# A change to a kernel

A Trainium2 kernel in Tile. Each change is traced through the code before it is run; then its result is given, and at the end why.

## The inputs

From the reference program:

~~~python
D_MODEL = 1024
BATCH = 1
SEQ = 256
DEPTH = 1
N_MEM = 256
NORM_EPS = 1e-6
NEG_INF = -1e30
MIX_WIDTH = D_MODEL
MOBA_WIDTH = MIX_WIDTH // 2
RET_WIDTH = MIX_WIDTH - MOBA_WIDTH
MOBA_HEAD_DIM = 64
MOBA_HEADS = MOBA_WIDTH // MOBA_HEAD_DIM
MOBA_BLOCK = 256
MOBA_TOPK = 3
MOBA_Q_BLOCK = 32
ROPE_THETA = 500000.0
ROPE_DIM = MOBA_HEAD_DIM // 4
RET_HEADS = 4
RET_V_DIM = RET_WIDTH // RET_HEADS
RET_QK_DIM = RET_V_DIM // 2
RET_CHUNK = 128
RET_THETA = 10000.0
CROSS_HEADS = 4
CROSS_HEAD_DIM = D_MODEL // CROSS_HEADS
D_FF = -(-8 * D_MODEL // (3 * 256)) * 256
W_MQ = MOBA_WIDTH
W_MK = MOBA_WIDTH
W_MV = MOBA_WIDTH
W_RQ = RET_HEADS * RET_QK_DIM
W_RK = RET_HEADS * RET_QK_DIM
W_RV = RET_WIDTH
W_RG = RET_WIDTH
IN_PROJ_WIDTH = W_MQ + W_MK + W_MV + W_RQ + W_RK + W_RV + W_RG
kernel_name = "hymba_moba_retnet_sandwich_layer"
_drawn_inputs = setup_inputs
def setup_inputs(seed: int = 0) -> dict:
    key = jax.random.key(seed)
    ks = jax.random.split(key, 16)
    def w(k, shape, fan_in):
        return jax.random.normal(k, shape, jnp.float32) * (fan_in ** -0.5)
    def gain(k):
        return 1.0 + 0.05 * jax.random.normal(k, (DEPTH, D_MODEL), jnp.float32)
    return {
        "x": jax.random.normal(ks[0], (BATCH, SEQ, D_MODEL), jnp.float32),
        "mem": jax.random.normal(ks[1], (BATCH, N_MEM, D_MODEL), jnp.float32),
        "g_pre_mix": gain(ks[2]),
        "w_in": w(ks[3], (DEPTH, D_MODEL, IN_PROJ_WIDTH), D_MODEL),
        "w_out": w(ks[4], (DEPTH, MIX_WIDTH, D_MODEL), MIX_WIDTH),
        "g_post_mix": gain(ks[5]),
        "g_pre_cross": gain(ks[6]),
        "g_mem": gain(ks[7]),
        "w_cq": w(ks[8], (DEPTH, D_MODEL, D_MODEL), D_MODEL),
        "w_ckv": w(ks[9], (DEPTH, D_MODEL, 2 * D_MODEL), D_MODEL),
        "w_co": w(ks[10], (DEPTH, D_MODEL, D_MODEL), D_MODEL),
        "g_post_cross": gain(ks[11]),
        "g_pre_ffn": gain(ks[12]),
        "w_gate_up": w(ks[13], (DEPTH, D_MODEL, 2 * D_FF), D_MODEL),
        "w_down": w(ks[14], (DEPTH, D_FF, D_MODEL), D_FF),
        "g_post_ffn": gain(ks[15]),
    }
def setup_inputs(seed=0):
    import zlib
    import numpy as np
    out = dict(_drawn_inputs(seed))
    spreads = {}
    factors = {}
    for name, (base, spread) in spreads.items():
        noise = np.random.default_rng([zlib.crc32(name.encode()), seed]).standard_normal(out[name].shape)
        drawn = base * np.exp(spread * noise) if base else spread * noise
        out[name] = __import__('jax').numpy.asarray(drawn.astype(out[name].dtype))
    for name, factor in factors.items():
        out[name] = (out[name] * factor).astype(out[name].dtype)
    return out
~~~

## The kernel

This version passes the check below. Parts that the changes do not touch are left out, as marked.

~~~python
from contextlib import ExitStack
import concourse.bass as bass
import concourse.tile as tile
from concourse import mybir
from concourse._compat import with_exitstack
F32 = mybir.dt.float32
F32R = mybir.dt.float32r
BF16 = mybir.dt.bfloat16
AF = mybir.ActivationFunctionType
ALU = mybir.AluOpType
AX = mybir.AxisListType
P = 128
D = 1024
EPS = 1e-6
MOBA_HEADS = 8
RET_HEADS = 4
CROSS_HEADS = 4
RING = 9
RAW = 5
WAIT = {
    "cpb0": 1, "cpb1": 0, "cpv0": 7, "cpv1": 3, "cu0": 1, "cu1": 4, "ex_c0": 0, "ex_c1": 1, "ex_m00": 0,
    "ex_m10": 0, "ex_m11": 12, "f0_0": 9, "f0_1": 3, "g_add": 0, "g_row": 1, "g_silu": 1, "gate0": 2,
    "gate1": 7, "gp1": 7, "gp2": 4, "k_add": 0, "k_hl": 2, "lag": 2, "low": 6, "mq": 0, "mrow": 4, "ms": 21,
    "mst": 5, "nm_c0": 7, "nm_c1": 5, "nm_m00": 5, "nm_m10": 8, "nm_m11": 2, "pace": 58, "pv0": 2, "pv1": 3,
    "q_hl": 0, "ro0": 5, "ro1": 8, "rope_k0": 3, "rope_k1": 7, "rope_q0": 4, "rope_q1": 5, "rope_r0": 3,
    "rope_r1": 9, "rs": 1, "rsc": 12, "sc_c0": 0, "sc_c1": 1, "u0": 3, "u1": 3, "u2": 1, "u_add": 0, "u_hl": 2,
    "xa_cross0": 2, "xa_cross1": 2, "xa_mix0": 3, "xa_mix1": 5, "xd": 3, "xh_cross0": 0, "xh_cross1": 0,
    "xh_mix0": 0, "xh_mix1": 3, "xrow": 3, "xs": 12, "xw_cross0": 2, "xw_cross1": 2, "y0": 1, "y1": 1, "forms": 0, "fs0": 2, "fs1": 2, "xw_mix0": 2, "xw_mix1": 5,
}
WARM = 8
EARLY = 4
UNITS = (1, 2, 3, 4)
PRODUCTS = {
    "P1": ("A", "A11"), "P2": ("G", "A12"), "P5": ("C", "S1"), "P6": ("A", "S2"),
    "P3": ("C", "S4"), "P7": ("A", "S3"), "P4": ("A", "A22"),
}
C_ID, C_MASK, C_MCOS, C_MSIN, C_RCOS, C_RSIN, C_DEC, C_END = 0, 128, 256, 288, 320, 448, 576, 1600
@with_exitstack
def tile_hybrid_layer(
    ctx: ExitStack,
    tc: tile.TileContext,
    gx: bass.AP,
    memT: bass.AP,
# ... lines 44 to 49 left out
):
    nc = tc.nc
    ctx.enter_context(tc.manual_schedule())
    cpool = ctx.enter_context(tc.tile_pool(name="cpool", bufs=1))
    hlp = ctx.enter_context(tc.tile_pool(name="hlp", bufs=RING))
    rawp = ctx.enter_context(tc.tile_pool(name="rawp", bufs=RAW))
    stp = ctx.enter_context(tc.tile_pool(name="stp", bufs=1))
    t2k = ctx.enter_context(tc.tile_pool(name="t2k", bufs=7))
    p4 = ctx.enter_context(tc.tile_pool(name="p4", bufs=2))
    pt4 = ctx.enter_context(tc.tile_pool(name="pt4", bufs=3))
    actp = ctx.enter_context(tc.tile_pool(name="actp", bufs=1))
    sm = ctx.enter_context(tc.tile_pool(name="sm", bufs=12))
    psS = ctx.enter_context(tc.tile_pool(name="psS", bufs=4, space=bass.MemoryType.PSUM))
    psB = ctx.enter_context(tc.tile_pool(name="psB", bufs=3, space=bass.MemoryType.PSUM))
    psC = ctx.enter_context(tc.tile_pool(name="psC", bufs=1, space=bass.MemoryType.PSUM))
    def tok(t):
        return slice(t * P, (t + 1) * P)
    def tmp2k(name):
        return t2k.tile([P, 512], F32, tag="t2k", name=name)
    def small(name):
        return sm.tile([P, 8], F32, tag="sm", name=name)
    def accS(name):
        return psS.tile([P, 512], F32, tag="S", name=name)
    def accB(name):
        return psB.tile([P, 512], F32, tag="B", name=name)
    def accC(name):
        return psC.tile([P, 4, P], F32, tag="C", name=name)
    cst = cpool.tile([P, C_END], F32, tag="cst", name="cst")
    xg = cpool.tile([P, 288], F32, tag="xg", name="xg")
    gp = xg[:, 0:32].rearrange("p (g k) -> p g k", g=4)
    x_sb = cpool.tile([P, 2, D], F32, tag="x", name="x_sb")
    identb = cpool.tile([P, P], BF16, tag="identb", name="identb")
    maskb = cpool.tile([P, P], BF16, tag="maskb", name="maskb")
    junk = cpool.tile([P, D], BF16, tag="junk", name="junk")
    mhalf = cpool.tile([P, 8], F32, tag="mhalf", name="mhalf")
# ... lines 85 to 90 left out
    T = {}
    rstd = {}
    emitted = set()
    def need(*keys):
        missing = [k for k in keys if k not in emitted]
        assert not missing, missing
    def st_tile(name, tag):
        T[name] = stp.tile([P, 2, 8, 256], F32R, tag=tag, name=name)
        return T[name]
    raws, hls = {}, {}
    loads, preps = [], []
    raw_free = {"raw": RAW}
    raw_pools = {"raw": rawp, "p4": p4, "pt4": pt4}
    def load_next():
        while loads and any(raw_free.values()):
            tag = next(t for t in raw_free if raw_free[t])
            raw_free[tag] -= 1
            q = loads.pop(0)
            raws[q] = (raw_pools[tag].tile([P, D], F32, tag=tag, name=f"raw{q}"), tag)
            nc.sync.dma_start(raws[q][0], weights[q])
    def release(q):
        raw_free[raws.pop(q)[1]] += 1
        load_next()
    def split_raw(h, raw, parts=1):
        t = hlp.tile([P, 2, D], F32R, tag="hl", name=f"hl{h}")
        w = D // parts
        for i in range(parts):
            n = slice(i * w, (i + 1) * w)
            nc.scalar.activation(t[:, 0, n], raw[:, n], AF.Copy)
            nc.vector.tensor_tensor(out=t[:, 1, n], in0=raw[:, n], in1=t[:, 0, n].bitcast(F32), op=ALU.subtract)
        hls[h] = t
    def split_weight(h, parts=1):
        kind, q, add, more, frees = preps[h]
        raw = raws[q][0]
        split_raw(h, raw, parts)
        if more is not None:
            nc.gpsimd.dma_start(raw, weights[more], accum_op=ALU.add)
        if h + 1 < len(preps) and preps[h + 1][2] is not None:
            q, add = preps[h + 1][1:3]
            nc.vector.tensor_tensor(out=raws[q][0], in0=raws[q][0], in1=raws[add][0], op=ALU.add)
        for r in frees:
            release(r)
    def inv_rms(key, ss0, ss1=None, n=1):
        v = small(f"v_{key}")
        if ss1 is None:
            nc.vector.tensor_scalar(v[:, :n], ss0, EPS, None, op0=ALU.add)
        else:
            nc.vector.tensor_scalar(v[:, :n], ss0, ss1, EPS, op0=ALU.add, op1=ALU.add)
        r = cpool.tile([P, 8], F32, tag=f"r_{key}", name=f"r_{key}")
        nc.gpsimd.tensor_tensor(out=r[:, :n], in0=v[:, :n], in1=mhalf[:, :n], op=ALU.pow)
        rstd[key] = r
        return r
    def mean_square(dst, src, n):
        nc.scalar.activation(junk[:, :n], src, AF.Square, scale=1.0 / 32.0, accum_out=dst)
    def gain_split(name, g, src, k):
        dst, cols = T[name], slice(0, 256)
        emitted.update(((name, k, 0), (name, k, 1)))
        nc.scalar.activation(dst[:, 0, k, cols], src, AF.Copy, scale=gp[:, g, k:k + 1])
        nc.vector.scalar_tensor_tensor(dst[:, 1, k, cols], src, gp[:, g, k:k + 1], dst[:, 0, k, cols].bitcast(F32),
                                       op0=ALU.mult, op1=ALU.subtract)
    def split4(name, k0, t, c, n=4):
        dst = T[name]
        k = k0
        if name == "fT":
            dst, k0 = T[name][:, (k0 // 4) % 2], 0
        nc.scalar.activation(dst[:, 0, k0:k0 + n, tok(t)], c[:, :n, :], AF.Copy)
        nc.vector.tensor_tensor(out=dst[:, 1, k0:k0 + n, tok(t)], in0=c[:, :n, :],
                                in1=dst[:, 0, k0:k0 + n, tok(t)].bitcast(F32), op=ALU.subtract)
        emitted.update((name, k + j, t) for j in range(n))
    def evac(dst, acc, r):
        nc.scalar.activation(dst, acc, AF.Copy, scale=r)
    def row_rms(key):
        T[f"R_{key}"] = cpool.tile([P, 256], F32, tag="R", name=f"R_{key}")
        c = accC(f"c_R_{key}")
        for t in range(2):
            nc.tensor.transpose(c[:, t, :], rstd[f"{key}{t}"][:, 0:1].to_broadcast([P, P]), ident)
        nc.scalar.activation(T[f"R_{key}"], c[:, 0:2, :].rearrange("p t k -> p (t k)"), AF.Copy)
    active = []
    step_no = [0]
    resumed = [0]
    def spawn(gen, wait=0):
        active.append([step_no[0] + wait, gen])
    def run_side():
        for item in list(active):
            while item[0] <= step_no[0]:
                resumed[0] += 1
                try:
                    item[0] = step_no[0] + next(item[1])
                except StopIteration:
                    active.remove(item)
                    break
# ... lines 182 to 201 left out
    def softmax_unit(key, n, keys, scale, fill, row=None, finish=None):
# ... lines 203 to 209 left out
        p = p4.tile([P, D], F32, tag="p4", name=f"p_{key}")
# ... lines 211 to 228 left out
        if finish is None:
            pt = pt4.tile([P, 8, P], F32, tag="pt4", name=f"ptT_{key}")
# ... lines 231 to 242 left out
    def moba_unit(t, g):
        keys = P * (t + 1)
        n = D // keys
        hn = n // 2
        def fill(s):
            need(f"q{t}", *[f"k{u}" for u in range(t + 1)])
            for i in range(hn):
# ... lines 250 to 260 left out
    def moba_units():
        yield from moba_unit(0, 0)
        yield WAIT["u1"]
        yield from moba_unit(1, 0)
        yield WAIT["u2"]
        yield from moba_unit(1, 1)
# ... lines 267 to 336 left out
        on = tmp2k(f"on{t}")
# ... lines 338 to 342 left out
    def ret_gate(t, acc):
        sg = tmp2k(f"rsg{t}")
        nc.scalar.activation(sg, acc, AF.Silu, scale=rstd[f"x{t}"][:, 0:1])
        on = T[f"ron{t}"]
        nc.vector.tensor_tensor(out=on, in0=on, in1=sg, op=ALU.mult)
        yield WAIT[f"gate{t}"]
        c = accC(f"c_ro{t}")
        for j in range(4):
            nc.tensor.transpose(c[:, j, :], on[:, j * P:(j + 1) * P], ident)
        split4("mixT", 4, t, c)
    posts = {}
    def load_gpost(i, wait=0):
        if wait:
            yield wait
        g = cpool.tile([P, D], F32, tag="gpost", name=f"gpost{i}")
        nc.sync.dma_start(g, gpost[i:i + 1, :].to_broadcast([P, D]))
        T["gpost"] = g
        yield 0
    def post_half(stage, t, half, acc):
        key = f"{stage}{t}"
        if key not in posts:
            posts[key] = (small(f"ss_{key}"), [None, None])
        ss, cg = posts[key]
        mean_square(ss[:, half:half + 1], acc, 512)
        cg[half] = tmp2k(f"cg_{key}{half}")
        nc.vector.tensor_tensor(out=cg[half], in0=acc, in1=T["gpost"][:, half * 512:(half + 1) * 512], op=ALU.mult)
    def post_add(stage, t):
        ss, cg = posts.pop(f"{stage}{t}")
        r = inv_rms(f"p_{stage}{t}", ss[:, 0:1], ss[:, 1:2])
        for half in range(2):
            xs = x_sb[:, t, half * 512:(half + 1) * 512]
            nc.vector.scalar_tensor_tensor(xs, cg[half], r[:, 0:1], xs, op0=ALU.mult, op1=ALU.add)
    def post_and_pre(stage, t, g, dst_name, key):
# ... lines 376 to 381 left out
        dst = T[dst_name]
# ... lines 383 to 385 left out
        for half in range(2):
# ... lines 387 to 393 left out
            for j in range(4):
                k = half * 4 + j
                nc.vector.scalar_tensor_tensor(dst[:, 1, k, tok(t)], a[:, j * P:(j + 1) * P], gp[:, g, k:k + 1],
                                               dst[:, 0, k, tok(t)].bitcast(F32), op0=ALU.mult, op1=ALU.subtract)
                emitted.add((dst_name, k, t))
            if half == 0:
                yield WAIT[f"xh_{stage}{t}"]
    def ffn_tokens(t, dst):
        ys = []
        for half in range(2):
            n = slice(half * 512, (half + 1) * 512)
            y = tmp2k(f"y{t}{half}")
            nc.vector.scalar_tensor_tensor(y, x_sb[:, t, n], rstd[f"x2{t}"][:, 0:1], T["gpre"][:, n], op0=ALU.mult,
                                           op1=ALU.mult)
            ys.append(y)
        if t == 0:
            T["af"] = actp.tile([P, 2048], F32, tag="ret", name="af")
        af = T["af"].rearrange("p (f n) -> p f n", f=4)
        yield WAIT[f"y{t}"]
        for half in range(2):
            a = accS(f"xt_cross{t}{half}")
            for j in range(4):
                nc.tensor.transpose(a[:, j * P:(j + 1) * P], ys[half][:, j * P:(j + 1) * P], ident)
            src = a.rearrange("p (j k) -> p j k", j=4)
            ks = slice(4 * half, 4 * half + 4)
            hi_lo(dst[:, 0, ks, tok(t)], dst[:, 1, ks, tok(t)], src)
            emitted.update(("x2T", k, t) for k in range(4 * half, 4 * half + 4))
            nc.scalar.activation(af[:, 2 * t + half, :], a, AF.Copy)
            if half == 0:
                yield WAIT[f"xh_cross{t}"]
        if t == 1:
            raw_free["pt4"] = 3
            raw_free["p4"] = 2
            load_next()
            yield WAIT["forms"]
            T["sh"] = actp.tile([P, 4, 512], F32R, tag="kT", name="sh")
            T["sl"] = actp.tile([P, 4, 512], F32R, tag="qv", name="sl")
            s = [tmp2k(f"s{i}") for i in range(4)]
            for i, (o, a, b, op) in enumerate(((0, af[:, 2, :], af[:, 3, :], ALU.subtract),
                                               (1, s[0], af[:, 0, :], ALU.subtract),
                                               (2, af[:, 0, :], af[:, 2, :], ALU.subtract),
                                               (3, s[1], af[:, 1, :], ALU.add))):
                nc.vector.tensor_tensor(out=s[o], in0=a, in1=b, op=op)
                nc.scalar.activation(T["sh"][:, o, :], s[o], AF.Copy)
                if i % 2 == 1:
                    for o in (i - 1, i):
                        nc.vector.tensor_tensor(out=T["sl"][:, o, :], in0=s[o], in1=T["sh"][:, o, :].bitcast(F32),
                                                op=ALU.subtract)
                        emitted.add(f"S{o + 1}")
                    yield 1
    def token_form(form, k):
        if form[0] == "A":
            t, kk = int(form[1]) - 1, 4 * (int(form[2]) - 1) + k
            need(("x2T", kk, t))
            return T["x2T"][:, 0, kk, tok(t)], T["x2T"][:, 1, kk, tok(t)]
        need(form)
        o = int(form[1]) - 1
        return T["sh"][:, o, k * P:(k + 1) * P], T["sl"][:, o, k * P:(k + 1) * P]
    def tri(dst, a, b, start, stop):
        nc.tensor.matmul(dst, a[0], b[0], start=start, stop=False, skip_group_check=True)
        nc.tensor.matmul(dst, a[0], b[1], start=False, stop=False, skip_group_check=True)
        nc.tensor.matmul(dst, a[1], b[0], start=False, stop=stop, skip_group_check=True)
    def hi_lo(hi, lo, src):
        nc.scalar.activation(hi, src, AF.Copy)
        nc.vector.tensor_tensor(out=lo, in0=src, in1=hi.bitcast(F32), op=ALU.subtract)
    def half_tiles(name):
        return [pt4.tile([P, 4, 256], F32R, tag="pt4", name=f"{name}{i}") for i in range(2)]
    def cross_unit(t):
        def fill(s):
            qh, ql, kh, kl = T["cqh"], T["cql"], T["ckh"], T["ckl"]
            for h in range(4):
                for kk in range(2):
                    k = 2 * h + kk
                    tri(s[h // 2][:, (h % 2) * 256:(h % 2 + 1) * 256],
                        (qh[:, k, tok(t)], ql[k // 4][:, k % 4, tok(t)]), (kh[:, k, :], kl[:, k, :]), kk == 0, kk == 1)
                if h == 1:
                    yield WAIT[f"sc_c{t}"]
            emitted.add(f"cs{t}")
        def finish(b, src):
            if "pth" not in T:
                need("cs0", "cs1")
                T["pth"] = actp.tile([P, 8, 256], F32R, tag="ret", name="pth")
                T["ptl"] = half_tiles("ptl")
            hi_lo(T["pth"][:, 4 * b:4 * b + 4, tok(t)], T["ptl"][b][:, :, tok(t)], src)
            emitted.add(f"pc{t}{b}")
        return softmax_unit(f"c{t}", 4, 256, 0.0625, fill, rstd[f"x1{t}"], finish)
    def cross_pv(hp):
        need(f"pc0{hp}", f"pc1{hp}")
        for pair in range(2):
            a = accS(f"co{hp}{pair}").rearrange("p (j q) -> p j q", j=2)
            k0 = 4 * hp + 2 * pair
            h = k0 // 2
            for i in range(2):
                n = slice((k0 + i) * P, (k0 + i + 1) * P)
                for mb in range(2):
                    tri(a[:, i, :], (T["cvh"][:, mb, n], T["cvl"][:, mb, n]),
                        (T["pth"][:, 2 * h + mb, :], T["ptl"][hp][:, 2 * pair + mb, :]), mb == 0, mb == 1)
            hi_lo(T["oT"][:, 0, k0:k0 + 2, :], T["oT"][:, 1, k0:k0 + 2, :], a)
            emitted.update(("oT", k0 + i, t) for i in range(2) for t in range(2))
            if pair == 0:
                yield WAIT[f"cpb{hp}"]
    def ffn_mult(j, t, up, wait):
        f = T[f"sg{j}_{t}"]
        nc.vector.tensor_tensor(out=f, in0=up, in1=f, op=ALU.mult)
        yield wait
        c = accC(f"c_f{j}_{t}")
        for i in range(4):
            nc.tensor.transpose(c[:, i, :], f[:, i * P:(i + 1) * P], ident)
        split4("fT", 4 * j, t, c)
    def ffn_gate(j, t, acc):
        sg = tmp2k(f"sg{j}_{t}")
        nc.scalar.activation(sg, acc, AF.Silu)
        T[f"sg{j}_{t}"] = sg
    def product_done(j, prod):
        bank = T["bank"]
        if prod == "P1":
            T["p1"] = tmp2k(f"p1_{j}")
            nc.scalar.activation(T["p1"], bank["A"], AF.Copy)
        elif prod == "P2":
            yield 0
            p1 = T["p1"]
            nc.vector.tensor_tensor(out=p1, in0=bank["G"], in1=p1, op=ALU.add)
            yield 1
            nc.scalar.activation(p1, p1, AF.Silu)
            T[f"sg{j}_0"] = p1
        elif prod == "P5":
            T["p5"] = tmp2k(f"p5_{j}")
            nc.scalar.activation(T["p5"], bank["C"], AF.Copy)
        elif prod == "P6":
            T["u2"] = tmp2k(f"u2_{j}")
            nc.scalar.activation(T["u2"], bank["A"], AF.Copy)
        elif prod == "P3":
            u2 = T["u2"]
            nc.vector.tensor_tensor(out=u2, in0=bank["C"], in1=u2, op=ALU.subtract)
            yield from ffn_mult(j, 0, u2, WAIT["fs0"])
        elif prod == "P7":
            p5 = T["p5"]
            nc.vector.tensor_tensor(out=p5, in0=p5, in1=bank["A"], op=ALU.subtract)
        else:
            p5 = T["p5"]
            ffn_gate(j, 1, bank["A"])
            yield 1
            yield from ffn_mult(j, 1, p5, WAIT["fs1"])
    def ffn_gate_T(i, acc):
        buf = tmp2k(f"sg{i}")
        T[f"sg{i}"] = buf
        sg = buf[:, 0:256]
        nc.scalar.activation(sg, acc[:, 256:512], AF.Copy)
        yield WAIT["g_add"]
        nc.vector.tensor_tensor(out=sg, in0=acc[:, 0:256], in1=sg, op=ALU.add)
        yield WAIT["g_silu"]
        nc.scalar.activation(sg, sg, AF.Silu)
        emitted.add(f"sg{i}")
    def ffn_up_T(i, acc):
        buf = T.pop(f"sg{i}")
        f = buf[:, 256:512]
        nc.scalar.activation(f, acc[:, 256:512], AF.Copy)
        yield WAIT["u_add"]
        need(f"sg{i}")
        nc.vector.tensor_tensor(out=f, in0=acc[:, 0:256], in1=f, op=ALU.add)
        nc.vector.tensor_tensor(out=f, in0=f, in1=buf[:, 0:256], op=ALU.mult)
        yield WAIT["u_hl"]
        hi_lo(T["f5"][:, 0, i % 4, :], T["f5"][:, 1, i % 4, :], f)
        emitted.update(("fT", i, t) for t in range(2))
    def final(t, half):
        nc.sync.dma_start(out[tok(t), half * 512:(half + 1) * 512], x_sb[:, t, half * 512:(half + 1) * 512])
    def in_done(chunk, t, acc):
        if chunk == 0:
# ... lines 562 to 582 left out
    def out_done(c, t, acc):
        post_half("mix", t, c, acc)
        if c == 1:
            spawn(post_and_pre("mix", t, 1, "x1T", "x1"))
            if t == 1:
                spawn(load_gpost(1, WAIT["gp1"]))
    def k_done(i, acc):
        kf = tmp2k(f"kf{i}")[:, 0:256]
        nc.scalar.activation(kf, acc[:, 256:512], AF.Copy)
        yield WAIT["k_add"]
        nc.vector.tensor_tensor(out=kf, in0=acc[:, 0:256], in1=kf, op=ALU.add)
        nc.vector.tensor_tensor(out=kf, in0=kf, in1=T["R_mem"], op=ALU.mult)
        yield WAIT["k_hl"]
        hi_lo(T["ckh"][:, i, :], T["ckl"][:, i, :], kf)
    def cq_done(i, acc):
        qf = tmp2k(f"qf{i}")[:, 0:256]
        nc.scalar.activation(qf, acc[:, 256:512], AF.Copy)
        yield WAIT["k_add"]
        nc.vector.tensor_tensor(out=qf, in0=acc[:, 0:256], in1=qf, op=ALU.add)
        yield WAIT["k_hl"] if i < 7 else WAIT["q_hl"]
        hi_lo(T["cqh"][:, i, :], T["cql"][i // 4][:, i % 4, :], qf)
        emitted.add(f"cq{i}")
        if i == 7:
            need(*[f"cq{k}" for k in range(8)])
            for t in range(2):
                spawn(cross_unit(t), WAIT[f"cu{t}"])
    def v_done(c, t, acc):
        if "cvh" not in T:
            need("cs0", "cs1")
            T["cvh"] = actp.tile([P, 2, D], F32R, tag="kT", name="cvh")
            T["cvl"] = actp.tile([P, 2, D], F32R, tag="qv", name="cvl")
        n = slice(c * 512, (c + 1) * 512)
        r = rstd[f"mem{t}"][:, 0:1]
        evac(T["cvh"][:, t, n], acc, r)
        nc.vector.scalar_tensor_tensor(T["cvl"][:, t, n], acc, r, T["cvh"][:, t, n].bitcast(F32), op0=ALU.mult,
                                       op1=ALU.subtract)
        if t == 1:
            spawn(cross_pv(c), WAIT[f"cpv{c}"])
    def co_done(c, t, acc):
        post_half("cross", t, c, acc)
        if c == 1:
            spawn(post_and_pre("cross", t, 3, "x2T", "x2"))
            if t == 1:
                spawn(load_gpost(2, WAIT["gp2"]))
        elif t == 0:
            T["gpre"] = pt4.tile([P, D], F32, tag="pt4", name="gpre")
            nc.sync.dma_start(T["gpre"], gpost[3:4, :].to_broadcast([P, D]))
# ... lines 630 to 642 left out
    steps = []
    nq = [0]
    def plain_blocks(n):
        h = len(preps)
        for _ in range(n):
            preps.append(("plain", nq[0], None, None, (nq[0],)))
            loads.append(nq[0])
            nq[0] += 1
        return h
    def col_steps(order, tiles, done, st, skip=0):
        count, seen = {}, {}
        for c, _ in order:
            count[c] = count.get(c, 0) + 1
        base = plain_blocks(len(order))
        seqs = [(i, t) for ts in tiles for i in range(len(order)) for t in ts]
        for i, t in seqs:
            c, kp = order[i]
            s = seen.get((c, t), 0)
            seen[(c, t)] = s + 1
            if i < skip:
                continue
            steps.append(("col", base + i, t, st, kp, (c, t), s == 0, s + 1 == count[c], done))
    def row_steps(tiles, done, st):
        for i in tiles:
            h = plain_blocks(1)
            for half in range(2):
                steps.append(("row", h, half, st, i, done))
    def plain(chunks):
        return [(c, kp) for c in chunks for kp in range(4)]
    both = [(0, 1)]
    first_then = [(0,), (1,)]
    starts = {}
    def mark(name):
        starts[name] = len(steps)
    mark("in")
    early = [(c, kp) for kp in range(4) for c in (0, 1)]
    for q in range(EARLY):
        for kk in range(2):
            steps.append(("first", q, kk, *early[q]))
            if q == 0:
                steps.append(("none", 0))
    col_steps(early, both, in_done, "xT", EARLY)
    for c in range(2, 6):
        col_steps(plain([c]), both, in_done, "xT")
    mark("out")
    for c in range(2):
        col_steps([(c, kp) for kp in (2, 3, 0, 1)], both, out_done, "mixT")
    mark("k")
    row_steps(range(8), k_done, "memT")
    mark("cq")
    row_steps(range(8), cq_done, "x1T")
    mark("v")
    col_steps(plain([0, 1]), both, v_done, "memT")
    mark("co")
    col_steps([(0, 0), (0, 1), (1, 0), (1, 1), (0, 2), (0, 3), (1, 2), (1, 3)], first_then, co_done, "oT")
    mark("ffn")
    def gu_first(j):
        def done(c, t, acc):
            if c == 0:
                ffn_gate(j, t, acc)
            else:
                spawn(ffn_mult(j, t, acc, WAIT[f"f0_{t}"]))
        return done
    def gu_done(i, acc):
        return ffn_up_T(i - 100, acc) if i >= 100 else ffn_gate_T(i, acc)
    def down_step(h, t, j, kk, halves=(0, 1)):
        steps.append(("down", h, t, j, kk, halves))
    def unit(j, down):
        q = nq[0]
        nq[0] += 8
        b11, b22, b21, b12 = (q, q + 1), (q + 2, q + 3), (q + 4, q + 5), (q + 6, q + 7)
        loads.extend((*b11, *b22, *b21))
        chain = {"P1": (b11, None, b12, ()), "P2": (b21, None, None, ()), "P5": (b11, None, None, ()),
                 "P6": (b11, b22, None, ()), "P3": (b22, None, b12, ()), "P4": (b11, b21, None, (b11, b21)),
                 "P7": (b22, None, None, (b22,))}
        at, free = {}, list(range(4))
        for p in ("P1", "P2", 0, "P5", "P6", 1, "P3", 2, "P4", 3, "P7"):
            if not isinstance(p, str):
                at[p] = plain_blocks(1)
                continue
            src, add, more, frees = chain[p]
            at[p] = len(preps)
            for b in range(2):
                preps.append((p, src[b], add and add[b], more and more[b], tuple(f[b] for f in frees)))
        for p in ("P1", "P2", "P5", 0, "P6", 1, "P3", 2, "P7", 3, "P4"):
            if isinstance(p, str):
                for b in range(2):
                    steps.append(("str", at[p] + b, j, p, b))
            else:
                for t in range(2):
                    down_step(at[p], t, down, p)
    col_steps(plain([0, 1]), first_then, gu_first(0), "x2T")
    unit(1, 0)
    unit(2, 1)
    row_steps([i + up for i in (20, 21) for up in (0, 100)], gu_done, "x2T")
    unit(3, 2)
    unit(4, 3)
    tail = [(4, kk) for kk in range(4)] + [(5, kk) for kk in range(2)]
    base = plain_blocks(len(tail))
    for i, (j, kk) in enumerate(tail):
        down_step(base + i, 0, j, kk)
    for half in range(2):
        for i, (j, kk) in enumerate(tail):
            down_step(base + i, 1, j, kk, (half,))
    last_use = {s[1]: i for i, s in enumerate(steps)}
    nc.vector.memset(junk[:, 0:512], 0.0)
    nc.gpsimd.memset(mhalf, -0.5)
    def raw_tile():
        q = loads.pop(0)
        raw_free["raw"] -= 1
        raws[q] = (rawp.tile([P, D], F32, tag="raw", name=f"raw{q}"), "raw")
        return raws[q][0]
    def load_weight():
        q = loads[0]
        nc.sync.dma_start(raw_tile(), weights[q])
    raw0 = raw_tile()
# ... lines 759 to 761 left out
    for _ in range(WARM):
        nc.tensor.matmul(warm, junk[:, 0:P], junk[:, 0:512], start=True, stop=True)
    qv = actp.tile([P, 2048], F32, tag="qv", name="qv")
    T["qT"] = qv[:, 0:1024].rearrange("p (j m) -> p j m", j=4)
    T["mv"] = qv[:, 1024:2048].rearrange("p (t d) -> p t d", t=2)
    kr = actp.tile([P, 2048], F32, tag="kT", name="kr")
# ... lines 768 to 770 left out
    T["rv"] = actp.tile([P, 2048], F32, tag="ret", name="rv")[:, 0:1024].rearrange("p (t d) -> p t d", t=2)
    st_tile("xT", "stA")
    st_tile("mixT", "stB")
    xr = [p4.tile([P, 4, 256], F32, tag="p4", name=f"xr{i}") for i in range(2)]
# ... lines 775 to 782 left out
    load_weight()
    def x_split(kp):
        for k in (2 * kp, 2 * kp + 1):
            gain_split("xT", 0, xr[k // 4][:, k % 4, :], k)
    def mem_stats():
        mn = []
        for t in range(2):
            m = pt4.tile([P, D], F32, tag="pt4", name=f"memn{t}")
# ... lines 791 to 801 left out
    def x_load():
        for t in range(2):
            nc.sync.dma_start(x_sb[:, t, :], x[tok(t), :])
        nc.sync.dma_start(cst[:, :C_DEC], consts[:, :C_DEC])
        yield 0
    def x_stats():
        nc.vector.tensor_copy(identb, ident)
        nc.vector.tensor_copy(maskb, cst[:, C_MASK:C_MASK + P])
        for t in range(2):
            ss = small(f"ss_x{t}")
            mean_square(ss[:, 0:1], x_sb[:, t, :], D)
            inv_rms(f"x{t}", ss[:, 0:1])
        yield 0
    def mem_split():
        mr = [p4.tile([P, 4, 256], F32, tag="p4", name=f"mr{i}") for i in range(2)]
        for i in range(2):
            nc.sync.dma_start(mr[i], memT[:, 4 * i:4 * i + 4, :])
        yield 4
        st_tile("memT", "stA")
        for k in range(8):
            gain_split("memT", 2, mr[k // 4][:, k % 4, :], k)
            yield 1
    raw = raw0
    hls[0] = hlp.tile([P, 2, D], F32R, tag="hl", name="hl0")
    for kk in range(2):
# ... lines 827 to 839 left out
    accs, downs = {}, {}
    for i, s in enumerate(steps):
# ... lines 842 to 844 left out
        if i == starts["k"]:
            st_tile("x1T", "stB")
            T["ckh"] = actp.tile([P, 8, 256], F32R, tag="kT", name="ckh")
            T["ckl"] = actp.tile([P, 8, 256], F32R, tag="qv", name="ckl")
        if i == starts["cq"]:
            T["cqh"] = actp.tile([P, 8, 256], F32R, tag="ret", name="cqh")
# ... lines 851 to 854 left out
            st_tile("x2T", "stA")
        if i == starts["ffn"]:
            f = stp.tile([P, 2, 2, 4, 256], F32R, tag="stB", name="fT")
            T["fT"] = f
        if s[0] == "row" and s[4] == 20 and s[2] == 0:
            T["f5"] = actp.tile([P, 2, 2, 256], F32R, tag="ret", name="f5")
        if s[0] == "first":
            _, q, kk, c, kp = s
            h = hls[q][:, :, kk * 512:(kk + 1) * 512]
            for a, (hx, hw) in enumerate(((0, 0), (1, 0), (0, 1))):
                for t in range(2):
                    begin = kp == 0 and kk == 0 and a == 0
                    if begin:
                        accs[(c, t)] = accS(f"acc{c}{t}")
                    nc.tensor.matmul(accs[(c, t)], T["xT"][:, hx, 2 * kp + kk, tok(t)], h[:, hw, :], start=begin,
                                     stop=False)
        elif s[0] == "col":
            _, q, t, st, kp, key, first, last, done = s
            if first:
                accs[key] = accC(f"acc{i}").rearrange("p j k -> p (j k)") if st == "memT" and key == (1, 0) else accB(f"acc{i}")
            acc = accs[key]
            h = hls[q].rearrange("p s (k n) -> p s k n", k=2)
            for kk in range(2):
                k = 2 * kp + kk
                need((st, k, t))
                xh = T[st][:, 0, k, tok(t)]
                xl = T[st][:, 1, k, tok(t)]
                nc.tensor.matmul(acc, xh, h[:, 0, kk, :], start=(first and kk == 0), stop=False)
                nc.tensor.matmul(acc, xh, h[:, 1, kk, :], start=False, stop=False)
                nc.tensor.matmul(acc, xl, h[:, 0, kk, :], start=False, stop=(last and kk == 1))
            if last:
                del accs[key]
                done(key[0], t, acc)
        elif s[0] == "row":
            _, q, half, st, nt, done = s
            if half == 0:
                accs["row"] = accB(f"acc{i}")
            acc = accs["row"]
            for k in range(4 * half, 4 * half + 4):
                need((st, k, 0), (st, k, 1))
                n = slice(k * P, (k + 1) * P)
                nc.tensor.matmul(acc.rearrange("p (s m) -> p s m", s=2), hls[q][:, 0, n], T[st][:, :, k, :],
                                 start=(k == 0), stop=False, skip_group_check=True)
                nc.tensor.matmul(acc[:, 0:256], hls[q][:, 1, n], T[st][:, 0, k, :], start=False, stop=(k == 7),
                                 skip_group_check=True)
            if half == 1:
                spawn(done(nt, acc))
        elif s[0] == "str":
            _, q, j, prod, b = s
            name, form = PRODUCTS[prod]
            if prod == "P1" and b == 0:
                T["bank"] = {}
            first = name not in T["bank"]
            if first:
                T["bank"][name] = accB(f"b{name}{j}")
            acc = T["bank"][name]
            h = hls[q].rearrange("p s (k n) -> p s k n", k=2)
            for kk in range(2):
                ah, al = token_form(form, 2 * b + kk)
                nc.tensor.matmul(acc, ah, h[:, 0, kk, :], start=first and kk == 0, stop=False, skip_group_check=True)
                nc.tensor.matmul(acc, ah, h[:, 1, kk, :], start=False, stop=False, skip_group_check=True)
                nc.tensor.matmul(acc, al, h[:, 0, kk, :], start=False, stop=b == 1 and kk == 1, skip_group_check=True)
            if b == 1:
                spawn(product_done(j, prod))
        elif s[0] == "down":
            _, q, t, j, kk, halves = s
            for half in halves:
                dk = (t, half)
                first = dk not in downs
                if first:
                    downs[dk] = accS(f"down{t}{half}")
                acc = downs[dk]
                last = j == 5 and kk == 1
                need(("fT", 4 * j + kk, t))
                f = T["f5"] if j == 5 else T["fT"][:, j % 2]
                fh, fl = f[:, 0, kk, tok(t)], f[:, 1, kk, tok(t)]
                wh = hls[q][:, 0, half * 512:(half + 1) * 512]
                wl = hls[q][:, 1, half * 512:(half + 1) * 512]
                nc.tensor.matmul(acc, fh, wh, start=first, stop=False, skip_group_check=True)
                nc.tensor.matmul(acc, fh, wl, start=False, stop=False, skip_group_check=True)
                nc.tensor.matmul(acc, fl, wh, start=False, stop=last, skip_group_check=True)
# ... lines 936 to 953 left out
def _layout(inputs):
    import numpy as np
    a = {k: np.asarray(v) for k, v in inputs.items()}
    def cols(w, c0, order, n=512):
        return [w[kp * 256:(kp + 1) * 256, c0:c0 + n].reshape(2, P, n).transpose(1, 0, 2).reshape(P, 2 * n)
                for kp in order]
    k4 = range(4)
    blocks = []
    w_in, w_out = a["w_in"][0], a["w_out"][0]
    for kp in k4:
        for c in (0, 1):
            blocks += cols(w_in, c * 512, (kp,))
    for c in (3, 4, 5, 2):
        blocks += cols(w_in, c * 512, k4)
    for c in range(2):
        blocks += cols(w_out, c * 512, (2, 3, 0, 1))
    def rows(w, i):
        return [w[:, i * P:(i + 1) * P].reshape(8, P, P).transpose(1, 0, 2).reshape(P, D)]
    w_cq, w_ckv, w_co = a["w_cq"][0], a["w_ckv"][0], a["w_co"][0]
    for w in (w_ckv, w_cq):
        for i in range(8):
            blocks += rows(w, i)
    for c in (2, 3):
        blocks += cols(w_ckv, c * 512, k4)
    for half in range(2):
        for c in range(2):
            blocks += cols(w_co, c * 512, (2 * half, 2 * half + 1))
    gu, dn = a["w_gate_up"][0], a["w_down"][0]
    ff = dn.shape[0]
    def down(j):
        return [dn[k * P:(k + 1) * P] for k in range(4 * j, min(4 * j + 4, ff // P))]
    def unit(j):
        b = []
        for c0, ks in ((0, (0, 1)), (ff, (2, 3)), (0, (2, 3)), (ff, (0, 1))):
            b += cols(gu, c0 + 512 * j, ks)
        return b + down(j - 1)
    blocks += cols(gu, 0, k4) + cols(gu, ff, k4) + unit(1) + unit(2)
    for i in (20, 21):
        blocks += rows(gu, i) + rows(gu, ff // P + i)
    blocks += unit(3) + unit(4) + down(4) + down(5)
    weights = np.stack(blocks)
    def tiles_T(v):
        return np.ascontiguousarray(v[0].T.reshape(8, P, 256).transpose(1, 0, 2))
    gpre = np.stack([a["g_pre_mix"][0], a["g_pre_cross"][0], a["g_mem"][0], a["g_pre_ffn"][0]])
    gpre = np.ascontiguousarray(gpre.reshape(4, 8, P).transpose(2, 0, 1))
    gpost = np.stack([a["g_post_mix"][0], a["g_post_cross"][0], a["g_post_ffn"][0], a["g_pre_ffn"][0]])
# ... lines 1000 to 1002 left out
    i = np.arange(P)
    c[:, C_MASK:C_MASK + P] = np.where(i[None, :] <= i[:, None], 0.0, -1e30)
    pos = np.arange(256, dtype=f4)
    m_inv = np.power(f4(500000.0), -np.arange(8, dtype=f4) * f4(2.0) / f4(16)).astype(f4)
    r_inv = (f4(1.0) / np.power(f4(10000.0), np.linspace(0.0, 1.0, 32, dtype=f4))).astype(f4)
    for inv, oc, os_ in ((m_inv, C_MCOS, C_MSIN), (r_inv, C_RCOS, C_RSIN)):
        ang = pos[:, None] * inv[None, :]
        co, si = np.cos(ang), np.sin(ang)
        d = 2 * inv.shape[0]
        for t in range(2):
            rows = slice(t * P, (t + 1) * P)
            c[:, oc + t * d:oc + (t + 1) * d] = np.concatenate([co[rows], co[rows]], axis=1)
            c[:, os_ + t * d:os_ + (t + 1) * d] = np.concatenate([-si[rows], si[rows]], axis=1)
    diff = np.arange(256, dtype=np.float64)[None, :] - i[:, None]
    for h in range(RET_HEADS):
        g = 1.0 - 2.0 ** (-5.0 - h)
        tab = np.where(diff >= 0, g ** np.maximum(diff, 0.0), 0.0) * 0.125
        c[:, C_DEC + h * 256:C_DEC + (h + 1) * 256] = tab
    return {
        "gx": np.concatenate([gpre.reshape(P, 32), tiles_T(a["x"]).reshape(P, 2048)], axis=1),
        "memT": tiles_T(a["mem"]),
# ... lines 1024 to 1028 left out
    }
def kernel(**inputs):
    import concourse.bacc as _bacc
    import concourse.tile as _tile
    from concourse import mybir as _mybir
    from concourse.bass_utils import run_bass_kernel_spmd as _run
    nc = _bacc.Bacc("TRN2", target_bir_lowering=False, num_devices=1)
    arrays, args = {}, []
    for name, v in _layout(inputs).items():
        arrays[f"in_{name}_dram"] = v
        args.append(nc.dram_tensor(f"in_{name}_dram", v.shape, _mybir.dt.from_np(v.dtype), kind="ExternalInput").ap())
    args.append(nc.dram_tensor("out_0_dram", (256, D), _mybir.dt.float32, kind="ExternalOutput").ap())
    with _tile.TileContext(nc) as tc:
        tile_hybrid_layer(tc, *args)
    r = _run(nc, [arrays], core_ids=[0])
    return r.results[0]["out_0_dram"].reshape(1, 256, D)
~~~

## The check

Each version is built for the chip and then run in the instruction-level simulator with its race detector on. The run must end, and the outputs must be finite and agree with the reference within bounds. A version can fail by a data race, a semaphore race, a deadlock, NaN or inf, wrong values, a read of memory that it has not written, or a refusal by the build. The simulator fills memory that was never written with NaN and refuses most reads of bytes that still belong to an earlier tile. Tile gives a tile its slot at its first write; tiles of one tag take their slots in the order in which the code first writes them, while other ready work may be reordered; a deadlock over slots is found when the kernel is built. The race detector takes semaphore waits and drains, with what follows from them, as order. Queue order serves between TensorE's matmuls and transposes, except in the row-tile case below; on another engine it does not order a compute instruction's write after an earlier compute instruction's read, whatever the distance. It also counts as data races, when nothing orders them, two engines on one PSUM bank and 32-partition quadrant, reads included; two matmuls from different row tiles of one tiling mode into one bank and quadrant; and two Pool instructions in which different Q7 cores both read or both write the same 16 partitions, the cores being counted from each operand's start partition. A wait on an engine's compute instruction covers its earlier compute instructions. Most reads of SBUF or PSUM bytes last written under another tensor's name are refused, padding included.

## Change 1, to the kernel above

~~~diff
--- before.py
+++ after.py
@@ -16,7 +16,7 @@
 RET_HEADS = 4
 CROSS_HEADS = 4
 RING = 9
-RAW = 5
+RAW = 8
 WAIT = {
     "cpb0": 1, "cpb1": 0, "cpv0": 7, "cpv1": 3, "cu0": 1, "cu1": 4, "ex_c0": 0, "ex_c1": 1, "ex_m00": 0,
     "ex_m10": 0, "ex_m11": 12, "f0_0": 9, "f0_1": 3, "g_add": 0, "g_row": 1, "g_silu": 1, "gate0": 2,
@@ -25,15 +25,55 @@
     "q_hl": 0, "ro0": 5, "ro1": 8, "rope_k0": 3, "rope_k1": 7, "rope_q0": 4, "rope_q1": 5, "rope_r0": 3,
     "rope_r1": 9, "rs": 1, "rsc": 12, "sc_c0": 0, "sc_c1": 1, "u0": 3, "u1": 3, "u2": 1, "u_add": 0, "u_hl": 2,
     "xa_cross0": 2, "xa_cross1": 2, "xa_mix0": 3, "xa_mix1": 5, "xd": 3, "xh_cross0": 0, "xh_cross1": 0,
-    "xh_mix0": 0, "xh_mix1": 3, "xrow": 3, "xs": 12, "xw_cross0": 2, "xw_cross1": 2, "y0": 1, "y1": 1, "forms": 0, "fs0": 2, "fs1": 2, "xw_mix0": 2, "xw_mix1": 5,
+    "xh_mix0": 0, "xh_mix1": 3, "xrow": 3, "xs": 12, "xw_cross0": 2, "xw_cross1": 2, "y0": 1, "y1": 1, "forms": 0, "fs0": 2, "fs1": 2, "f1": 1, "c11": 0, "xw_mix0": 2, "xw_mix1": 5,
 }
 WARM = 8
 EARLY = 4
-UNITS = (1, 2, 3, 4)
+UNITS = 5
 PRODUCTS = {
     "P1": ("A", "A11"), "P2": ("G", "A12"), "P5": ("C", "S1"), "P6": ("A", "S2"),
     "P3": ("C", "S4"), "P7": ("A", "S3"), "P4": ("A", "A22"),
 }
+CHAIN = {
+    "P1": ("b11", None, "b12", ()), "P2": ("b21", None, None, ()), "P5": ("b11", None, None, ()),
+    "P6": ("b11", "b22", None, ()), "P3": ("b22", None, "b12", ()), "P4": ("b11", "b21", None, ("b11", "b21")),
+    "P7": ("b22", None, None, ("b22",)),
+}
+def ffn_plan():
+    rows = [(i + up) for i in (20, 21) for up in (0, 100)]
+    downs = [[("down", 4 * j + k) for k in range(4)] for j in range(UNITS)]
+    def weave(j, prods, fill):
+        out = []
+        for n, p in enumerate(prods):
+            out += [(p, j, b) for b in range(2)]
+            out += fill.get(n, [])
+        return out
+    fill = [("row", i) for i in rows]
+    head = weave(0, ("P1", "P2"), {}) + weave(1, ("P1", "P2"), {})
+    pe, prep = list(head), list(head)
+    at = {k: [f] for k, f in enumerate(fill)}
+    pe += weave(0, ("P5", "P6", "P3", "P7", "P4"), at)
+    prep += weave(0, ("P5", "P6", "P3", "P4", "P7"), at)
+    for j in range(1, UNITS):
+        d = downs[j - 1]
+        lead = 0 if j == 1 else 2
+        first = () if j == 1 else ("P1", "P2")
+        pe += weave(j, (*first, "P5", "P6", "P3", "P7", "P4"), {lead + k: [f] for k, f in enumerate(d)})
+        if j == 1:
+            prep += weave(j, ("P5", "P6", "P3", "P4", "P7"), {k: [f] for k, f in enumerate(d)})
+        else:
+            prep += weave(j, ("P1", "P2", "P5", "P6", "P3", "P4", "P7"),
+                          {1: [d[0]], 3: [d[1]], 4: [d[2]], 5: [d[3]]})
+    tail = [("down", k) for k in range(16, 22)]
+    prep += tail
+    loads = []
+    for item in prep:
+        keys = [item]
+        if item[0] in CHAIN:
+            src, add = CHAIN[item[0]][:2]
+            keys = [(n, item[1], item[2]) for n in (src, add) if n]
+        loads += [k for k in keys if k not in loads]
+    return pe, prep, loads, [("b12", j, b) for j in range(UNITS) for b in range(2)]
 C_ID, C_MASK, C_MCOS, C_MSIN, C_RCOS, C_RSIN, C_DEC, C_END = 0, 128, 256, 288, 320, 448, 576, 1600
 @with_exitstack
 def tile_hybrid_layer(
@@ -416,9 +456,12 @@
                 nc.tensor.transpose(a[:, j * P:(j + 1) * P], ys[half][:, j * P:(j + 1) * P], ident)
             src = a.rearrange("p (j k) -> p j k", j=4)
             ks = slice(4 * half, 4 * half + 4)
-            hi_lo(dst[:, 0, ks, tok(t)], dst[:, 1, ks, tok(t)], src)
+            f = af[:, 2 * t + half, :].rearrange("p (j k) -> p j k", j=4)
+            nc.scalar.activation(dst[:, 0, ks, tok(t)], src, AF.Copy)
+            nc.scalar.activation(f, src, AF.Copy)
+            nc.vector.tensor_tensor(out=dst[:, 1, ks, tok(t)], in0=f, in1=dst[:, 0, ks, tok(t)].bitcast(F32),
+                                    op=ALU.subtract)
             emitted.update(("x2T", k, t) for k in range(4 * half, 4 * half + 4))
-            nc.scalar.activation(af[:, 2 * t + half, :], a, AF.Copy)
             if half == 0:
                 yield WAIT[f"xh_cross{t}"]
         if t == 1:
@@ -493,47 +536,44 @@
             if pair == 0:
                 yield WAIT[f"cpb{hp}"]
     def ffn_mult(j, t, up, wait):
-        f = T[f"sg{j}_{t}"]
+        f = T.pop(f"sg{j}_{t}")
         nc.vector.tensor_tensor(out=f, in0=up, in1=f, op=ALU.mult)
         yield wait
         c = accC(f"c_f{j}_{t}")
         for i in range(4):
             nc.tensor.transpose(c[:, i, :], f[:, i * P:(i + 1) * P], ident)
         split4("fT", 4 * j, t, c)
-    def ffn_gate(j, t, acc):
-        sg = tmp2k(f"sg{j}_{t}")
-        nc.scalar.activation(sg, acc, AF.Silu)
-        T[f"sg{j}_{t}"] = sg
     def product_done(j, prod):
-        bank = T["bank"]
+        bank = T[f"bank{j}"]
         if prod == "P1":
-            T["p1"] = tmp2k(f"p1_{j}")
-            nc.scalar.activation(T["p1"], bank["A"], AF.Copy)
+            T[f"p1_{j}"] = tmp2k(f"p1_{j}")
+            nc.scalar.activation(T[f"p1_{j}"], bank["A"], AF.Copy)
         elif prod == "P2":
-            yield 0
-            p1 = T["p1"]
+            yield WAIT["c11"]
+            p1 = T.pop(f"p1_{j}")
             nc.vector.tensor_tensor(out=p1, in0=bank["G"], in1=p1, op=ALU.add)
             yield 1
             nc.scalar.activation(p1, p1, AF.Silu)
             T[f"sg{j}_0"] = p1
         elif prod == "P5":
-            T["p5"] = tmp2k(f"p5_{j}")
-            nc.scalar.activation(T["p5"], bank["C"], AF.Copy)
+            T[f"p5_{j}"] = tmp2k(f"p5_{j}")
+            nc.scalar.activation(T[f"p5_{j}"], bank["C"], AF.Copy)
         elif prod == "P6":
-            T["u2"] = tmp2k(f"u2_{j}")
-            nc.scalar.activation(T["u2"], bank["A"], AF.Copy)
+            T[f"u2_{j}"] = tmp2k(f"u2_{j}")
+            nc.scalar.activation(T[f"u2_{j}"], bank["A"], AF.Copy)
         elif prod == "P3":
-            u2 = T["u2"]
+            u2 = T.pop(f"u2_{j}")
             nc.vector.tensor_tensor(out=u2, in0=bank["C"], in1=u2, op=ALU.subtract)
             yield from ffn_mult(j, 0, u2, WAIT["fs0"])
         elif prod == "P7":
-            p5 = T["p5"]
+            p5 = T[f"p5_{j}"]
             nc.vector.tensor_tensor(out=p5, in0=p5, in1=bank["A"], op=ALU.subtract)
         else:
-            p5 = T["p5"]
-            ffn_gate(j, 1, bank["A"])
-            yield 1
-            yield from ffn_mult(j, 1, p5, WAIT["fs1"])
+            sg = tmp2k(f"sg{j}_1")
+            nc.scalar.activation(sg, bank["A"], AF.Silu)
+            T[f"sg{j}_1"] = sg
+            yield WAIT["f1"]
+            yield from ffn_mult(j, 1, T.pop(f"p5_{j}"), WAIT["fs1"])
     def ffn_gate_T(i, acc):
         buf = tmp2k(f"sg{i}")
         T[f"sg{i}"] = buf
@@ -696,54 +736,35 @@
     mark("co")
     col_steps([(0, 0), (0, 1), (1, 0), (1, 1), (0, 2), (0, 3), (1, 2), (1, 3)], first_then, co_done, "oT")
     mark("ffn")
-    def gu_first(j):
-        def done(c, t, acc):
-            if c == 0:
-                ffn_gate(j, t, acc)
-            else:
-                spawn(ffn_mult(j, t, acc, WAIT[f"f0_{t}"]))
-        return done
+    pe_order, prep_order, load_order, extra = ffn_plan()
+    block = {k: nq[0] + n for n, k in enumerate(load_order + extra)}
+    loads.extend(range(nq[0], nq[0] + len(load_order)))
+    at = {}
+    for item in prep_order:
+        at[item] = len(preps)
+        if item[0] in CHAIN:
+            src, add, more, frees = CHAIN[item[0]]
+            src, add, more = (n and block[(n, *item[1:])] for n in (src, add, more))
+            preps.append((item, src, add, more, tuple(block[(n, *item[1:])] for n in frees)))
+        else:
+            preps.append((item, block[item], None, None, (block[item],)))
     def gu_done(i, acc):
         return ffn_up_T(i - 100, acc) if i >= 100 else ffn_gate_T(i, acc)
-    def down_step(h, t, j, kk, halves=(0, 1)):
-        steps.append(("down", h, t, j, kk, halves))
-    def unit(j, down):
-        q = nq[0]
-        nq[0] += 8
-        b11, b22, b21, b12 = (q, q + 1), (q + 2, q + 3), (q + 4, q + 5), (q + 6, q + 7)
-        loads.extend((*b11, *b22, *b21))
-        chain = {"P1": (b11, None, b12, ()), "P2": (b21, None, None, ()), "P5": (b11, None, None, ()),
-                 "P6": (b11, b22, None, ()), "P3": (b22, None, b12, ()), "P4": (b11, b21, None, (b11, b21)),
-                 "P7": (b22, None, None, (b22,))}
-        at, free = {}, list(range(4))
-        for p in ("P1", "P2", 0, "P5", "P6", 1, "P3", 2, "P4", 3, "P7"):
-            if not isinstance(p, str):
-                at[p] = plain_blocks(1)
-                continue
-            src, add, more, frees = chain[p]
-            at[p] = len(preps)
-            for b in range(2):
-                preps.append((p, src[b], add and add[b], more and more[b], tuple(f[b] for f in frees)))
-        for p in ("P1", "P2", "P5", 0, "P6", 1, "P3", 2, "P7", 3, "P4"):
-            if isinstance(p, str):
-                for b in range(2):
-                    steps.append(("str", at[p] + b, j, p, b))
-            else:
-                for t in range(2):
-                    down_step(at[p], t, down, p)
-    col_steps(plain([0, 1]), first_then, gu_first(0), "x2T")
-    unit(1, 0)
-    unit(2, 1)
-    row_steps([i + up for i in (20, 21) for up in (0, 100)], gu_done, "x2T")
-    unit(3, 2)
-    unit(4, 3)
-    tail = [(4, kk) for kk in range(4)] + [(5, kk) for kk in range(2)]
-    base = plain_blocks(len(tail))
-    for i, (j, kk) in enumerate(tail):
-        down_step(base + i, 0, j, kk)
+    for item in pe_order:
+        if item[0] in CHAIN:
+            steps.append(("str", at[item], item[1], item[0], item[2]))
+        elif item[0] == "row":
+            for half in range(2):
+                steps.append(("row", at[item], half, "x2T", item[1], gu_done))
+        else:
+            for t in range(2):
+                steps.append(("down", at[item], t, item[1] // 4, item[1] % 4, (0, 1)))
+    tail = [(k, at[("down", k)]) for k in range(16, 22)]
+    for k, h in tail:
+        steps.append(("down", h, 0, k // 4, k % 4, (0, 1)))
     for half in range(2):
-        for i, (j, kk) in enumerate(tail):
-            down_step(base + i, 1, j, kk, (half,))
+        for k, h in tail:
+            steps.append(("down", h, 1, k // 4, k % 4, (half,)))
     last_use = {s[1]: i for i, s in enumerate(steps)}
     nc.vector.memset(junk[:, 0:512], 0.0)
     nc.gpsimd.memset(mhalf, -0.5)
@@ -902,12 +923,11 @@
         elif s[0] == "str":
             _, q, j, prod, b = s
             name, form = PRODUCTS[prod]
-            if prod == "P1" and b == 0:
-                T["bank"] = {}
-            first = name not in T["bank"]
+            bank = T.setdefault(f"bank{j}", {})
+            first = name not in bank
             if first:
-                T["bank"][name] = accB(f"b{name}{j}")
-            acc = T["bank"][name]
+                bank[name] = accB(f"b{name}{j}")
+            acc = bank[name]
             h = hls[q].rearrange("p s (k n) -> p s k n", k=2)
             for kk in range(2):
                 ah, al = token_form(form, 2 * b + kk)
@@ -980,17 +1000,16 @@
             blocks += cols(w_co, c * 512, (2 * half, 2 * half + 1))
     gu, dn = a["w_gate_up"][0], a["w_down"][0]
     ff = dn.shape[0]
-    def down(j):
-        return [dn[k * P:(k + 1) * P] for k in range(4 * j, min(4 * j + 4, ff // P))]
-    def unit(j):
-        b = []
-        for c0, ks in ((0, (0, 1)), (ff, (2, 3)), (0, (2, 3)), (ff, (0, 1))):
-            b += cols(gu, c0 + 512 * j, ks)
-        return b + down(j - 1)
-    blocks += cols(gu, 0, k4) + cols(gu, ff, k4) + unit(1) + unit(2)
-    for i in (20, 21):
-        blocks += rows(gu, i) + rows(gu, ff // P + i)
-    blocks += unit(3) + unit(4) + down(4) + down(5)
+    where = {"b11": (0, 0), "b12": (ff, 0), "b21": (0, 2), "b22": (ff, 2)}
+    _, _, load_order, extra = ffn_plan()
+    for item in load_order + extra:
+        if item[0] == "down":
+            blocks.append(dn[item[1] * P:(item[1] + 1) * P])
+        elif item[0] == "row":
+            blocks += rows(gu, item[1] if item[1] < 100 else ff // P + item[1] - 100)
+        else:
+            c0, kp = where[item[0]]
+            blocks += cols(gu, c0 + 512 * item[1], (kp + item[2],))
     weights = np.stack(blocks)
     def tiles_T(v):
         return np.ascontiguousarray(v[0].T.reshape(8, P, 256).transpose(1, 0, 2))
@@ -1032,7 +1051,7 @@
     import concourse.tile as _tile
     from concourse import mybir as _mybir
     from concourse.bass_utils import run_bass_kernel_spmd as _run
-    nc = _bacc.Bacc("TRN2", target_bir_lowering=False, num_devices=1)
+    nc = _bacc.Bacc("TRN2", target_bir_lowering=False, num_devices=1, dynamic_dma_scratch_size=4096)
     arrays, args = {}, []
     for name, v in _layout(inputs).items():
         arrays[f"in_{name}_dram"] = v
~~~

### Trace

1. Hunks in order.
   - `RAW` 5 to 8 (tag `raw`, [P, D] F32, 4096 B per slot).
   - `WAIT` gains `f1`, `c11`. `UNITS` becomes 5. New `CHAIN` and `ffn_plan` give the PE order, prep order, load order and the `b12` blocks.
   - `ffn_tokens`: the low part of `x2T` is taken from `af` (SBUF) instead of PSUM.
   - `ffn_mult` pops `sg`. `ffn_gate` is removed. `product_done` uses keys per `j`.
   - Step building: preps and steps come from the plan. Feed-forward chunk 0 now takes the seven-product path, and the rows move.
   - `str` branch: `T["bank"]` becomes `T[f"bank{j}"]`, tag `B` of `psB`.
   - `_layout`: blocks are written in `load_order + extra`.
   - `Bacc` gets `dynamic_dma_scratch_size=4096`.

2. Space. `raw` grows by 3 × 4096 = 12288 B per partition. The Trainium skill's SBUF page puts the usual descriptor scratch at 16 KiB per partition; a setting of 4096 gives back 16384 − 4096 = 12288 B.
   - Printed tiles before the change: cpool about 23456 B plus the small `r_` tiles, `hl` 73728, `raw` 20480, `stp` 32768, `t2k` 14336, `p4` 8192, `pt4` 12288, `actp` 24576, `sm` 384. That is 210208 B of about 212,800.
   - After: 222496 of about 225,100. The margin of about 2,600 B is unchanged, and the `r_` tiles (16 × 32 B) fit in it as they did.

3. The `af` source. `nc.scalar.activation(f, src, AF.Copy)` writes `af[:, 2 * t + half, :]` through a view. The DVE then reads `f` and the high part, both SBUF and both starting at partition 0. `af` is allocated at t = 0, before this line. The producer on ScalarE precedes the reader in code and Tile adds the wait. The copy is F32, so the subtraction sees the same values. Sound.

4. Weight order. `block` in the kernel numbers `load_order + extra` from `nq[0]`, and `_layout` appends in that same order, one block per item (`cols(..., (kp + b,))`, `rows` of one tile, or a slice of `dn`). `where` gives b11 (0, 0), b12 (ff, 0), b21 (0, 2), b22 (ff, 2), as the old `unit` had them. Indices agree.

5. Sums in raw tiles. `split_weight(h)` adds for `h + 1`. For P6_0 b0 the preceding prep is row 20, which therefore runs `b11 += b22`. For P4_0 b0 it is row 21. The order P1, P5, P6, P3, P4, P7 within a unit is that of the old chain, so b22 is still original at P6, and `b12` joins it only after P3. These values hold for j = 0 as for j = 1.

6. Raw slots. The head holds b11_0, b21_0, b11_1, b21_1: 8 blocks, the whole of `raw`. Row 20 and b22_0 need `p4`/`pt4`, opened in `ffn_tokens` at t = 1. At P6_0 the live set is 8 + 1 + 2 = 11 of 13. Could row 20 be split before those slots open? The code that paces `split_weight` is in the omitted lines after the `down` branch, so this cannot be settled.

7. `fT` timing. P4_0 ends at step i: Silu, `yield WAIT["f1"]` (1), multiply, `yield WAIT["fs1"]` (2), transposes and `split4`. Then i+1 and i+2 are P5_1, i+3 is down 0 for t = 0, and i+4 is down 0 for t = 1, whose `need(("fT", 0, 1))` is the tight one. The key is emitted 3 steps after the first resume, hence before step i+4 whether the side work runs after step i or at the start of i+1. Buffer `(k0 // 4) % 2`: j = 2 overwrites buffer 0 only after downs 0 to 3 in phase 1. Closed.

8. `ret` tag. `f5` is created at row 20 half 0, now the eleventh feed-forward step. `af` has its last reads in the forms. P5_0's `need("S1")` at the ninth step asks for the first pair, and the second pair follows one step after the first. So `af` is finished in code order before `f5` is first written.

9. Does `psB` suffice? `accB` draws tag `B` with `bufs=3`. Running the PE order:
   - P1_0 takes bank 1 (`bA0`). P6, P7 and P4 accumulate into it (`"P6": ("A", "S2")`, `first` false), so it lives until the Silu after P4_0.
   - P2_0 takes bank 2 (`bG0`), released after its add in `product_done`.
   - P1_1 takes bank 3 (`bA1`), live until P4_1.
   - P2_1 (`bG1`) takes bank 2 once `bG0` is read, and returns it after its add.
   - P5_0 takes bank 2 (`bC0`). `"P3": ("C", "S4")` accumulates into the same tile, so its last reader is the subtract after P3_0.
   - `weave(0, ("P5", "P6", "P3", "P7", "P4"), at)` puts row 20 straight after P5_0. Half 0 runs `accs["row"] = accB(f"acc{i}")`: a fourth live tile of three.

10. Can any of the three be free by then? `bA0` waits for P6_0, P7_0 and P4_0; `bC0` for P3_0; `bA1` for P4_1. All those matmuls stand after row 20 on TensorE in the emitted order, and the kernel enters `tc.manual_schedule()`. In that manual order row 20's first matmul, blocked on a slot, holds back P6_0 and P3_0, which would have freed one. That closes a cycle.
    - Escape would need P6_0 and P3_0 moved ahead of row 20, which a manual order does not suggest.
    - The old plan placed the rows between units, with `A`, `G`, `C` of only one unit alive, which explains how 3 banks sufficed.
    - `psS` and `psC` have their own tags, so a tile of tag `B` cannot take their slots.

11. Remaining places. `T.pop` of `sg{j}_{t}`, `u2`, `p1` and `p5` each follow a write under the same key; P7 reads `p5` before P4's generator pops it. The `hl` ring: P4, row 121 and P7 occupy 5 slots at once, and the tail needs 6 of 9. Neither stops the build by itself.

12. Weighing. The slot cycle in `psB` follows from printed lines and is reached at row 20 whatever the timing, given the written order. The raw-slot question of step 6 rests on unseen lines and ranks below it. The forecast is that the build finds a deadlock: row 20's accumulator waits for one of `bA0`, `bA1`, `bC0`, whose releases wait behind it on TensorE.

Verdict before the run: it deadlocks (chance of passing: 7 in 100).

### Result

The version deadlocked.

~~~text
DeadlockException: Deadlock detected!
Tile acc140_2339 (needed by I-2340, InstMatmult from kernel.py::917) is waiting for a slot of tag 'B' of pool 'psB' (bufs=3); all of that tag's slots are held by bA0_2169, bA1_2222, bC0_2314.
Tile raw81_2378 (needed by I-2379, InstDMACopy from kernel.py::150) is waiting for a slot of tag 'raw' of pool 'rawp' (bufs=8); all of that tag's slots are held by raw64_1731, raw65_1805, raw67_1854, raw68_1885, raw69_1896, raw70_1907, raw71_1966, raw80_2376.
If the tiles on a line above must be live at the same time, raise bufs= for their tag or give some of them another tag.
  line 1060, in kernel: with _tile.TileContext(nc) as tc:
~~~

## Trying a fix

Steps 9 and 10 found it: acc140 is row 20's accumulator, a fourth tile for three `B` slots held by bA0, bA1 and bC0. The raw81 line is likely a consequence: b11_0 (raw64) is freed only by P4_0's preparation. The repair keeps rows outside bC0's life.

~~~diff
--- before.py
+++ after.py
@@ -53,5 +53,5 @@
     pe, prep = list(head), list(head)
     at = {k: [f] for k, f in enumerate(fill)}
-    pe += weave(0, ("P5", "P6", "P3", "P7", "P4"), at)
+    pe += [fill[0]] + weave(0, ("P5", "P6", "P3", "P7", "P4"), {2: [fill[1]], 3: [fill[2]], 4: [fill[3]]})
     prep += weave(0, ("P5", "P6", "P3", "P4", "P7"), at)
     for j in range(1, UNITS):
~~~

Row 20 takes bG1's slot before P5_0; row 120 takes bC0's after P3_0. Rows 21 and 121 follow P7_0 and P4_0, so three banks suffice. Preparation and load order stay as built, and every `hl` tile needed nine places later is consumed in time. The new risk is that row 20 needs its split weight two steps earlier, which rests on left-out pacing; a hidden slot cycle is possible but less likely. Chance of passing: 76 in 100.

The patched version passed the check.

The pass confirms that the new row positions end the slot cycle, and that the raw line, called likely, was no separate fault, since those loads are unchanged; the patched version was not run on a chip. The patch cures the fault. It gives up change 1's placing of one row between each two of unit 0's products P5, P6, P3, P7 and P4, and row 120 now waits for `bC0`'s subtraction.

## Why change 1 failed

A tag has only `bufs` slots, and when all are held a tile waits for its slot until an earlier tile's last access, read or write, is done. Where, for every slot of the tag, that reader depends on a matmul that stands later in the manual TensorE order than the waiting one, the wait never ends. The rule comes from the pool's `bufs=3`, the written order and the message. In the earlier kernel the rows stood between whole units, where no product bank still awaited a matmul.

On a chip. The build stops while the instructions are being ordered, so no program exists and nothing reaches a chip.

The trace in hindsight. Steps 9 and 10 decided it: their three holders and the blocked row 20 are those the message prints. The patch moves the row instead of moving P6_0 and P3_0, the escape that step 10 named, so row 20 asks before `bC0` is taken. Step 10 was therefore too strict in saying that an escape would need that move. Step 6 was left open on omitted lines: the patched version keeps those raw loads and passes, so that doubt is no separate fault. The same pass also shows that the tiles fit, as step 2 concluded, though not its exact sum.

To carry over. When a reordering interleaves several accumulations on one PSUM tag, list at each step which accumulators still await a matmul, and compare that count plus the new tile with `bufs`.
